# Rescheduling the adaLN modulation rows (fused multiply and sum on the Vector engine) and the first gate weight pair around the branch, gate and merge phases

A Trainium2 kernel in Tile, reviewed for correctness before it was run.

## The reference

~~~python
import jax
import jax.numpy as jnp
from jax import lax
import numpy as np
D_MODEL = 1024
BATCH = 1
SEQ = 512
DEPTH = 1
CTX_LEN = 256
GRID_W = 64
CHUNK = 64
EPS = 1e-6
GLA_HEADS = 4
GLA_DK = D_MODEL // 2
GLA_DV = D_MODEL
GLA_DK_HEAD = GLA_DK // GLA_HEADS
GLA_DV_HEAD = GLA_DV // GLA_HEADS
GLA_RANK = 16
GLA_TAU = 16.0
MLSTM_HEADS = 4
MLSTM_DK = D_MODEL // 2
MLSTM_DV = D_MODEL
MLSTM_DK_HEAD = MLSTM_DK // MLSTM_HEADS
MLSTM_DV_HEAD = MLSTM_DV // MLSTM_HEADS
MLSTM_CONV = 3
D_FF = -(-8 * D_MODEL // (3 * 256)) * 256
IN_SIZES = (GLA_DK, GLA_DK, GLA_DV, GLA_DV, 2 * GLA_RANK,
            MLSTM_DK, MLSTM_DK, MLSTM_DV, MLSTM_DV, 4 * MLSTM_HEADS,
            2 * D_MODEL)
N_IN = sum(IN_SIZES)
kernel_name = 'hybrid_gla_mlstm_prefix_dit_block'
def _rms_norm(x, g):
    xf = x.astype(jnp.float32)
    y = xf * lax.rsqrt(jnp.mean(xf * xf, axis=-1, keepdims=True) + EPS)
    return (y * g.astype(jnp.float32)).astype(x.dtype)
def _modulate(h, shift, scale):
    return h * (1 + scale) + shift
def _swiglu(u, w_in, w_out):
    a, b = jnp.split(u @ w_in, 2, axis=-1)
    return (jax.nn.silu(a) * b) @ w_out
def _split_cols(a):
    idx = [int(s) for s in np.cumsum(IN_SIZES)[:-1]]
    return jnp.split(a, idx, axis=-1)
def _heads(a, n):
    B, T, C = a.shape
    return a.reshape(B, T, n, C // n).transpose(0, 2, 1, 3)
def _head_rms_norm(h, g, dtype):
    h = h * lax.rsqrt(jnp.mean(h * h, axis=-1, keepdims=True) + EPS)
    B, H, T, d = h.shape
    return (h.transpose(0, 2, 1, 3).reshape(B, T, H * d) * g.astype(jnp.float32)).astype(dtype)
def _to_colmajor(a):
    B, T, C = a.shape
    rows = T // GRID_W
    return a.reshape(B, rows, GRID_W, C).swapaxes(1, 2).reshape(B, T, C)
def _from_colmajor(a):
    B, T, C = a.shape
    rows = T // GRID_W
    return a.reshape(B, GRID_W, rows, C).swapaxes(1, 2).reshape(B, T, C)
def _centred_conv(a, w, b):
    pad = MLSTM_CONV // 2
    T = a.shape[1]
    ap = jnp.pad(a, ((0, 0), (pad, pad), (0, 0)))
    return sum(ap[:, j:j + T] * w[j] for j in range(MLSTM_CONV)) + b
def _chunks(a):
    B, H, T = a.shape[:3]
    a = a.reshape((B, H, T // CHUNK, CHUNK) + a.shape[3:])
    return jnp.moveaxis(a, 2, 0)
def _unchunk(o, T):
    o = jnp.moveaxis(o, 0, 2)
    return o.reshape(o.shape[:2] + (T,) + o.shape[4:])
def _gla_scan(q, k, v, log_a, s0):
    mask = jnp.tril(jnp.ones((CHUNK, CHUNK), dtype=bool))
    def step(s, inp):
        qc, kc, vc, gc = inp
        b = jnp.cumsum(gc, axis=2)
        b_last = b[:, :, -1:, :]
        q_dec = qc * jnp.exp(b)
        scores = jnp.einsum('bhld,bhmd->bhlm', q_dec, kc * jnp.exp(-b))
        scores = jnp.where(mask, scores, 0.0)
        o = (jnp.einsum('bhlm,bhmv->bhlv', scores, vc)
             + jnp.einsum('bhld,bhdv->bhlv', q_dec, s))
        s_new = (jnp.exp(b_last[:, :, 0, :, None]) * s
                 + jnp.einsum('bhld,bhlv->bhdv', kc * jnp.exp(b_last - b), vc))
        return s_new, o
    s_fin, o = lax.scan(step, s0, tuple(_chunks(a) for a in (q, k, v, log_a)))
    return _unchunk(o, q.shape[2]), s_fin
def _mlstm_scan(q, k, v, log_i, log_f, state0):
    mask = jnp.tril(jnp.ones((CHUNK, CHUNK), dtype=bool))
    def step(carry, inp):
        c, nv, m = carry
        qc, kc, vc, ic, fc = inp
        b = jnp.cumsum(fc, axis=-1)
        log_intra = b[..., :, None] - b[..., None, :] + ic[..., None, :]
        log_intra = jnp.where(mask, log_intra, -jnp.inf)
        log_inter = b + m[..., None]
        m_q = jnp.maximum(log_inter, jnp.max(log_intra, axis=-1))
        w_intra = jnp.exp(log_intra - m_q[..., None]) * jnp.einsum('bhld,bhmd->bhlm', qc, kc)
        w_inter = jnp.exp(log_inter - m_q)
        num = (jnp.einsum('bhlm,bhmv->bhlv', w_intra, vc)
               + w_inter[..., None] * jnp.einsum('bhld,bhdv->bhlv', qc, c))
        den = jnp.sum(w_intra, axis=-1) + w_inter * jnp.einsum('bhld,bhd->bhl', qc, nv)
        h = num / jnp.maximum(jnp.abs(den), jnp.exp(-m_q))[..., None]
        b_last = b[..., -1]
        log_key = b_last[..., None] - b + ic
        m_new = jnp.maximum(b_last + m, jnp.max(log_key, axis=-1))
        w_key = jnp.exp(log_key - m_new[..., None])
        decay = jnp.exp(b_last + m - m_new)
        c_new = decay[..., None, None] * c + jnp.einsum('bhl,bhld,bhlv->bhdv', w_key, kc, vc)
        n_new = decay[..., None] * nv + jnp.einsum('bhl,bhld->bhd', w_key, kc)
        return (c_new, n_new, m_new), h
    state, h = lax.scan(step, state0, tuple(_chunks(a) for a in (q, k, v, log_i, log_f)))
    return _unchunk(h, q.shape[2]), state
def _flip_t(a):
    return jnp.flip(a, axis=2)
def _identity(a):
    return a
def _bidirectional(scan_fn, lat_dirs, ctx_dirs, init):
    outs_l, outs_c = [], []
    for d in range(2):
        flip = _flip_t if d == 1 else _identity
        o_c, st = scan_fn(*[flip(a) for a in ctx_dirs[d]], init)
        o_l, _ = scan_fn(*[flip(a) for a in lat_dirs[d]], st)
        outs_l.append(flip(o_l))
        outs_c.append(flip(o_c))
    return outs_l[0] + outs_l[1], outs_c[0] + outs_c[1]
def _gla_inputs(q, k, v, lr, w_up, b_dec):
    B, T, _ = q.shape
    q = _heads(q, GLA_HEADS).astype(jnp.float32) * GLA_DK_HEAD ** -0.5
    k = _heads(k, GLA_HEADS).astype(jnp.float32)
    v = _heads(v, GLA_HEADS).astype(jnp.float32)
    lr = lr.reshape(B, T, 2, GLA_RANK)
    z = jnp.einsum('btdr,drk->dbtk', lr, w_up) + b_dec[:, None, None, :]
    log_a = jax.nn.log_sigmoid(z.astype(jnp.float32)) / GLA_TAU
    return ((q, k, v, _heads(log_a[0], GLA_HEADS)),
            (q, k, v, _heads(log_a[1], GLA_HEADS)))
def _mlstm_inputs(q, k, v, gates, conv_w, conv_b, b_gate):
    qk = jax.nn.silu(_centred_conv(jnp.concatenate([q, k], axis=-1), conv_w, conv_b))
    q, k = jnp.split(qk, 2, axis=-1)
    q = _heads(q, MLSTM_HEADS).astype(jnp.float32)
    k = _heads(k, MLSTM_HEADS).astype(jnp.float32) * MLSTM_DK_HEAD ** -0.5
    v = _heads(v, MLSTM_HEADS).astype(jnp.float32)
    B, T, _ = gates.shape
    g = (gates.reshape(B, T, 4, MLSTM_HEADS) + b_gate).astype(jnp.float32)
    g = g.transpose(2, 0, 3, 1)
    return ((q, k, v, g[0], jax.nn.log_sigmoid(g[1])),
            (q, k, v, g[2], jax.nn.log_sigmoid(g[3])))
def _mixer(u, u_c, w_in, gla_w_up, gla_b_dec, gla_norm_g, conv_w, conv_b, b_gate,
           mlstm_norm_g, w_br_gla, w_br_mlstm, w_out, need_ctx):
    B = u.shape[0]
    p = _split_cols(u @ w_in)
    pc = _split_cols(u_c @ w_in)
    gla_lat = _gla_inputs(p[0], p[1], p[2], p[4], gla_w_up, gla_b_dec)
    gla_ctx = _gla_inputs(pc[0], pc[1], pc[2], pc[4], gla_w_up, gla_b_dec)
    s0 = jnp.zeros((B, GLA_HEADS, GLA_DK_HEAD, GLA_DV_HEAD), jnp.float32)
    o_l, o_c = _bidirectional(_gla_scan, gla_lat, gla_ctx, s0)
    cm = [_to_colmajor(p[j]) for j in (5, 6, 7, 9)]
    m_lat = _mlstm_inputs(*cm, conv_w, conv_b, b_gate)
    m_ctx = _mlstm_inputs(pc[5], pc[6], pc[7], pc[9], conv_w, conv_b, b_gate)
    st0 = (jnp.zeros((B, MLSTM_HEADS, MLSTM_DK_HEAD, MLSTM_DV_HEAD), jnp.float32),
           jnp.zeros((B, MLSTM_HEADS, MLSTM_DK_HEAD), jnp.float32),
           jnp.zeros((B, MLSTM_HEADS), jnp.float32))
    h_l, h_c = _bidirectional(_mlstm_scan, m_lat, m_ctx, st0)
    def merge(pp, o, h):
        y_gla = _head_rms_norm(o, gla_norm_g, u.dtype) * jax.nn.silu(pp[3])
        y_m = h * jax.nn.sigmoid(pp[8])
        gate_gla, gate_m = jnp.split(jax.nn.sigmoid(pp[10]), 2, axis=-1)
        y = gate_gla * (y_gla @ w_br_gla) + gate_m * (y_m @ w_br_mlstm)
        return y @ w_out
    mix = merge(p, o_l, _from_colmajor(_head_rms_norm(h_l, mlstm_norm_g, u.dtype)))
    mix_c = merge(pc, o_c, _head_rms_norm(h_c, mlstm_norm_g, u.dtype)) if need_ctx else None
    return mix, mix_c
def setup_inputs(seed: int = 0) -> dict:
    key = jax.random.key(seed)
    ks = jax.random.split(key, 24)
    def nrm(k, shape, scale):
        return jax.random.normal(k, shape, jnp.float32) * scale
    D, L = D_MODEL, DEPTH
    f_bias = jnp.stack([jnp.zeros((MLSTM_HEADS,), jnp.float32),
                        jnp.linspace(3.0, 6.0, MLSTM_HEADS, dtype=jnp.float32),
                        jnp.zeros((MLSTM_HEADS,), jnp.float32),
                        jnp.linspace(3.0, 6.0, MLSTM_HEADS, dtype=jnp.float32)])
    return {
        'x': nrm(ks[0], (BATCH, SEQ, D), 1.0),
        'c': nrm(ks[1], (BATCH, D), 1.0),
        'ctx': nrm(ks[2], (BATCH, CTX_LEN, D), 1.0),
        'c_ctx': nrm(ks[3], (D,), 1.0),
        'w_ada': nrm(ks[4], (L, D, 6 * D), D ** -0.5),
        'b_ada': nrm(ks[5], (L, 6 * D), 0.01),
        'norm1_g': 1.0 + nrm(ks[6], (L, D), 0.01),
        'w_in': nrm(ks[7], (L, D, N_IN), D ** -0.5),
        'gla_w_up': nrm(ks[8], (L, 2, GLA_RANK, GLA_DK), GLA_RANK ** -0.5),
        'gla_b_dec': nrm(ks[9], (L, 2, GLA_DK), 0.1),
        'gla_norm_g': 1.0 + nrm(ks[10], (L, GLA_DV), 0.01),
        'mlstm_conv_w': nrm(ks[11], (L, MLSTM_CONV, 2 * MLSTM_DK), MLSTM_CONV ** -0.5),
        'mlstm_conv_b': nrm(ks[12], (L, 2 * MLSTM_DK), 0.01),
        'mlstm_b_gate': nrm(ks[13], (L, 4, MLSTM_HEADS), 0.1) + f_bias,
        'mlstm_norm_g': 1.0 + nrm(ks[14], (L, MLSTM_DV), 0.01),
        'w_br_gla': nrm(ks[15], (L, GLA_DV, D), GLA_DV ** -0.5),
        'w_br_mlstm': nrm(ks[16], (L, MLSTM_DV, D), MLSTM_DV ** -0.5),
        'w_out': nrm(ks[17], (L, D, D), D ** -0.5),
        'norm2_g': 1.0 + nrm(ks[18], (L, D), 0.01),
        'w_ffn_in': nrm(ks[19], (L, D, 2 * D_FF), D ** -0.5),
        'w_ffn_out': nrm(ks[20], (L, D_FF, D), D_FF ** -0.5),
        'final_g': 1.0 + nrm(ks[21], (D,), 0.01),
    }
def reference(x, c, ctx, c_ctx, w_ada, b_ada, norm1_g, w_in, gla_w_up, gla_b_dec,
              gla_norm_g, mlstm_conv_w, mlstm_conv_b, mlstm_b_gate, mlstm_norm_g,
              w_br_gla, w_br_mlstm, w_out, norm2_g, w_ffn_in, w_ffn_out, final_g):
    h_ctx = ctx
    silu_c = jax.nn.silu(c)
    silu_cc = jax.nn.silu(c_ctx)
    for i in range(DEPTH):
        need_ctx = i + 1 < DEPTH
        mod = (silu_c @ w_ada[i] + b_ada[i])[:, None, :]
        mod_c = silu_cc @ w_ada[i] + b_ada[i]
        sh1, sc1, g1, sh2, sc2, g2 = jnp.split(mod, 6, axis=-1)
        sh1c, sc1c, g1c, sh2c, sc2c, g2c = jnp.split(mod_c, 6, axis=-1)
        u = _modulate(_rms_norm(x, norm1_g[i]), sh1, sc1)
        u_c = _modulate(_rms_norm(h_ctx, norm1_g[i]), sh1c, sc1c)
        mix, mix_c = _mixer(u, u_c, w_in[i], gla_w_up[i], gla_b_dec[i], gla_norm_g[i],
                            mlstm_conv_w[i], mlstm_conv_b[i], mlstm_b_gate[i], mlstm_norm_g[i],
                            w_br_gla[i], w_br_mlstm[i], w_out[i], need_ctx)
        x = x + g1 * mix
        x = x + g2 * _swiglu(_modulate(_rms_norm(x, norm2_g[i]), sh2, sc2),
                             w_ffn_in[i], w_ffn_out[i])
        if need_ctx:
            h_ctx = h_ctx + g1c * mix_c
            h_ctx = h_ctx + g2c * _swiglu(_modulate(_rms_norm(h_ctx, norm2_g[i]), sh2c, sc2c),
                                          w_ffn_in[i], w_ffn_out[i])
    return _rms_norm(x, final_g)
_first_inputs = setup_inputs
def setup_inputs(seed=0):
    import zlib
    import numpy as np
    out = dict(_first_inputs(seed))
    spreads = {}
    factors = {'b_ada': 3.35,
     'norm1_g': 8.0,
     'gla_b_dec': 2.745,
     'gla_norm_g': 8.0,
     'mlstm_conv_b': 8.0,
     'mlstm_norm_g': 8.0,
     'norm2_g': 7.98,
     'final_g': 5.403}
    for name, (base, spread) in spreads.items():
        noise = np.random.default_rng([zlib.crc32(name.encode()), seed]).standard_normal(out[name].shape)
        drawn = base * np.exp(spread * noise) if base else spread * noise
        out[name] = jnp.asarray(drawn.astype(out[name].dtype))
    for name, factor in factors.items():
        out[name] = (out[name] * factor).astype(out[name].dtype)
    return out
_narrow_inputs = setup_inputs
def setup_inputs(seed=0):
    out = dict(_narrow_inputs(seed))
    wider = {'gla_norm_g': 4.94,
     'mlstm_conv_w': 6.63,
     'mlstm_conv_b': 12.0,
     'mlstm_norm_g': 12.0,
     'norm2_g': 5.31,
     'final_g': 5.91}
    for name, times in wider.items():
        mean = out[name].mean()
        out[name] = (mean + times * (out[name] - mean)).astype(out[name].dtype)
    return out
_drawn_inputs = setup_inputs
def setup_inputs(seed=0):
    import zlib
    import numpy as np
    out = dict(_drawn_inputs(seed))
    spreads = {}
    factors = {'mlstm_conv_w': 6.271, 'mlstm_conv_b': 8.0, 'mlstm_norm_g': 3.42}
    for name, (base, spread) in spreads.items():
        noise = np.random.default_rng([zlib.crc32(name.encode()), seed]).standard_normal(out[name].shape)
        drawn = base * np.exp(spread * noise) if base else spread * noise
        out[name] = jnp.asarray(drawn.astype(out[name].dtype))
    for name, factor in factors.items():
        out[name] = (out[name] * factor).astype(out[name].dtype)
    return out
~~~

## The kernel before

This version passed the check below.

Parts that the change does not touch are left out, as marked.

~~~python
from contextlib import ExitStack
import numpy as np
import concourse.bass as bass
import concourse.tile as tile
from concourse import mybir
from concourse._compat import with_exitstack
F32 = mybir.dt.float32
F32R = mybir.dt.float32r
I32 = mybir.dt.int32
AF = mybir.ActivationFunctionType
ALU = mybir.AluOpType
PSUM = bass.MemoryType.PSUM
P = 128
D = 1024
SEQ = 512
CTX = 256
TOK = CTX + SEQ
NK = D // P
GRID_W = 64
ROWS = SEQ // GRID_W
CH = 128
NCH = TOK // CH
H = 4
DKH = 128
DVH = 256
TAU = 16.0
NFF = 22
EPS = 1e-6
BIG = 1e30
QSCALE = DKH ** -0.5
BLK = 1032
NRAW, NHI, NLO = 3, 4, 4
R_P3 = 0.6
W2A, W2B, M2 = 3, 2, (4, 1, 1, 0)
LOADS = """
    a10 a11 a30 c1 a12 c0 a13 a33 a32 a31 a20 w0 a21 a01 w1 x0 a22 x1 x2 a00 x3 a23 a02 a03
"""
WHOLE = "00 02 03 10 11 12 13 21 22 30 31 32"
ORDER = """
# ... lines 40 to 45 left out
TCARGS = dict(schedule_with_timeline_sim=True)
EW = NCH * (CH + 1)
V_BADA = 0
V_N1 = 48
V_N2 = 56
V_FIN = 64
V_GN = 72
V_MN = 80
V_CW = 88
V_CB = 112
V_BDEC = 120
V_BI = 128
V_BF = 129
NV = 130
@with_exitstack
def block_kernel(ctx: ExitStack, tc: tile.TileContext, a, out):
    nc = tc.nc
    vec, act, pool, pe, sync = nc.vector, nc.scalar, nc.gpsimd, nc.tensor, nc.sync
    cst = ctx.enter_context(tc.tile_pool(name="cst", bufs=1))
    wp = ctx.enter_context(tc.tile_pool(name="wp", bufs=1))
    bp = ctx.enter_context(tc.tile_pool(name="bp", bufs=1))
    sp = ctx.enter_context(tc.tile_pool(name="sp", bufs=1))
    pp = ctx.enter_context(tc.tile_pool(name="pp", bufs=1, space=PSUM))
    def blk(name, dt=F32):
        return bp.tile([P, BLK], dt, name=name, tag="blk", bufs=29)
    def mid(name):
        return bp.tile([P, EW], F32, name=name, tag="mid", bufs=8)
    def tmp(name, dt=F32):
        return bp.tile([P, 516], dt, name=name, tag="tmp", bufs=7)
    def psm(name):
        return pp.tile([P, 512], F32, name=name, tag="mm", bufs=4)
    def psx(name):
        return pp.tile([P, 512], F32, name=name, tag="mx", bufs=4)
    def small(name, n, bufs=2):
        return sp.tile([P, n], F32, name=name, tag=name, bufs=bufs)
    def vc(i, n=1):
        return vcol[:, i:i + n]
    def interleave(main, fill, rate=1.0):
        due, more = 0.0, True
        for _ in main:
            due += rate
            while more and due >= 1.0:
                due -= 1.0
                more = next(fill, StopIteration) is not StopIteration
        drain(fill)
    def chain(*gens):
        for g in gens:
            yield from g
    def drain(*gens):
        for g in gens:
            for _ in g:
                pass
    ones = cst.tile([P, P], F32, name="ones")
# ... lines 99 to 101 left out
    cc = cst.tile([P, NK, 2], F32, name="cc")
# ... lines 103 to 106 left out
    for n in LOADS.split():
# ... lines 108 to 112 left out
        elif n[0] == "w":
            raw = wp.tile([P, NK, P], F32, name="wraw", tag="wraw", bufs=NRAW)
# ... lines 115 to 121 left out
    vcol = cst.tile([P, NV], F32, name="vcol")
    act.dma_start(vcol, a["vec"])
    ident = cst.tile([P, P], F32, name="ident")
# ... lines 125 to 129 left out
    sel = cst.tile([P, 8], F32R, name="sel")
# ... lines 131 to 134 left out
    silc = cst.tile([P, NK, 4], F32, name="silc")
# ... lines 136 to 138 left out
    epsc = cst.tile([P, 1], F32, name="epsc")
    vec.memset(epsc, EPS)
    halfd = cst.tile([P, P], F32, name="halfd")
# ... lines 142 to 177 left out
    def wload(src, shape=(P, NK, P)):
        raw = wp.tile(list(shape), F32, name="wraw", tag="wraw", bufs=NRAW)
        sync.dma_start(raw[:, :src.shape[1]], src)
        return raw, src.shape[1]
    def wsplit(raw, n):
        hi = wp.tile(list(raw.shape), F32R, name="whi", tag="whi", bufs=NHI)
        lo = wp.tile(list(raw.shape), F32R, name="wlo", tag="wlo", bufs=NLO)
# ... lines 185 to 188 left out
    def wtile_blk(src):
# ... lines 190 to 195 left out
        return hi, lo
    def mm3(ps, wh, wl, xh, xl, first, last):
        pe.matmul(ps, lhsT=wh, rhs=xh, start=first, stop=False)
        pe.matmul(ps, lhsT=wh, rhs=xl, start=False, stop=False)
        pe.matmul(ps, lhsT=wl, rhs=xh, start=False, stop=last)
    s4 = cst.tile([P, NK, 2, 2], F32, name="s4")
    scr = cst.tile([P, NK, 4], F32R, name="scr")
# ... lines 203 to 220 left out
    lrg = [wp.tile([P, NK, P], F32R, name="whi", tag="whi", bufs=NHI),
           wp.tile([P, NK, P], F32R, name="wlo", tag="wlo", bufs=NLO)]
    gk0 = [wp.tile([P, NK, P], F32R, name="whi", tag="whi", bufs=NHI),
           wp.tile([P, NK, P], F32R, name="wlo", tag="wlo", bufs=NLO)]
# ... lines 225 to 233 left out
    def step(name):
# ... lines 235 to 267 left out
        elif op == "H":
            g, c = divmod(i, 10)
            hi = [bp.tile([P, EW], F32R, name="ahi", tag="mid", bufs=8)[:, :512] for _ in range(2)]
# ... lines 271 to 273 left out
        elif op == "L":
# ... lines 275 to 277 left out
            lo = wp.tile([P, NK, P], F32R, name="alo", tag=tag, bufs=n).rearrange("p k c -> p (k c)")
# ... lines 279 to 315 left out
        elif op in ("uh", "ch"):
            hi, lo, src, bc, scale, shift = mod_args(op, i)
            act.activation(hi, st_[f"{op[0]}t{i}"], AF.Identity, bias=shift)
        elif op in ("ul", "cl"):
            hi, lo, src, bc, scale, shift = mod_args(op, i)
# ... lines 321 to 333 left out
    rmask = cst.tile([P, EW], F32, name="rmask")
# ... lines 335 to 395 left out
    e64 = cst.tile([P, 8, NCH], F32, name="e64")
    gl = cst.tile([P, 8, NCH], F32, name="gl")
# ... lines 398 to 475 left out
    CHAIN = ((0, 1, 2, 3, 4, 5), (1, 0, 5, 4, 3, 2))
    rrb = blk("rrb", F32R)
    gcol = cst.tile([P, NCH, 8], F32, name="gcol")
    wkc = cst.tile([P, NCH, 8], F32, name="wkc")
    emq = cst.tile([P, 4, 8], F32, name="emq")
    decb = cst.tile([P, 8, NCH], F32, name="decb")
    mcb = cst.tile([P, 8, NCH], F32, name="mcb")
    c6 = cst.tile([64, 6, NCH], F32, name="c6")
    def rev(ap):
        return ap[:, ::-1]
    def mlstm_rows():
        R = slice(0, 64)
# ... lines 488 to 580 left out
    def gla_mix(h0, gv, go):
        hs_ = (h0, h0 + 1)
        am, T = {}, {}
        for h in hs_:
            a2 = blk(f"a2_{h}")
            for d in range(2):
# ... lines 587 to 593 left out
                s3 = s.rearrange("p (c t) -> p c t", t=CH)
                pool.affine_select(s3, s3, [[0, 4], [sgn, CH]], ALU.is_ge, 0.0, base=0, channel_multiplier=-sgn)
                vec.tensor_tensor(qd[dh], qd[dh], cbc(gl[:, dh, 1 + d:5 + d], 4), op=ALU.mult)
            am[h] = a2[:, 0:512]
# ... lines 598 to 627 left out
        for t in range(4):
# ... lines 629 to 636 left out
            for x in range(2):
                jk = tmp("jk")[:, :DVH]
                act.activation(jk, og[:, x * DVH:(x + 1) * DVH], AF.Square, accum_out=ssq[:, 2 * t + x:2 * t + x + 1])
            yield
        head_norm(ssq, go, "g")
# ... lines 642 to 675 left out
    def mlstm_mix(h0, mv, mo):
        hs_ = (h0, h0 + 1)
        pm, qs = {}, {}
        for h in hs_:
# ... lines 680 to 685 left out
            for d in range(2):
                dh = d * 4 + h
                one = sel[:, dh:dh + 1].to_broadcast([P, P])
                psd = psx("ps_D")
                pe.matmul(psd, lhsT=one, rhs=rrb[:, :SEQ], start=True, stop=True)
                pm[dh] = pmb[:, d * 512:(d + 1) * 512]
                qs[dh] = qsb[:, d * 512:(d + 1) * 512]
                for t in range(4):
                    s = slice(t * CH, (t + 1) * CH)
                    vec.tensor_scalar(pm[dh][:, s], psd[:, s], gcol[:, 2 + t, dh:dh + 1], 0.0, op0=ALU.add, op1=ALU.min)
                act.activation(pm[dh], pm[dh], AF.Exp)
                sgn = 1 if d == 0 else -1
                p3_ = pm[dh].rearrange("p (c t) -> p c t", t=CH)
                pool.affine_select(p3_, p3_, [[0, 4], [sgn, CH]], ALU.is_ge, 0.0, base=0, channel_multiplier=-sgn)
                for t in range(4):
                    s = slice(t * CH, (t + 1) * CH)
                    act.activation(qs[dh][:, s], psd[:, s], AF.Exp, bias=mcb[:, dh, 2 + t:3 + t])
                vec.tensor_tensor(pm[dh], pss, pm[dh], op=ALU.mult)
                vec.tensor_tensor(qs[dh], qs[dh], mq[h], op=ALU.mult)
                yield
        kw = {}
        def keys(cs, dirs):
            ps = psx("ps_mkT")
            for x in range(4):
                h, c = h0 + x // 2, cs[x % 2]
                pe.transpose(ps[:, x * P:(x + 1) * P], mk[h][:, c * CH:(c + 1) * CH], ident)
            for dd in dirs:
                t = tmp("kw")
                for x in range(2):
                    d = dd if dd is not None else x
                    dst = t[:, :512].rearrange("p (h c t) -> p h c t", h=2, t=P)[:, :, x]
                    src = ps.rearrange("p (h c t) -> p h c t", h=2, t=P)[:, :, x]
                    wk = wkc[:, cs[x], 4 * d + h0:4 * d + h0 + 2]
                    vec.tensor_tensor(dst, src, wk.unsqueeze(2).to_broadcast([P, 2, P]), op=ALU.mult)
                    for h in hs_:
                        o = (h - h0) * 256 + x * P
                        kw[(4 * d + h, cs[x])] = t[:, o:o + P]
        ssq = small("ssq", 8)
        prev, seen = {}, set()
        for i in range(5):
            if i == 0:
                keys((0, 1), (0, 1))
            elif i == 2:
                keys((2, 5), (None,))
            elif i == 3:
                keys((3, 4), (0, 1))
            cn = [mid(f"cn{h}_{i}") for h in hs_]
            for x in range(4):
                h, d = h0 + x // 2, x % 2
                dh, c = 4 * d + h, CHAIN[d][i]
                ps = psx("ps_mU")
                pe.matmul(ps[:, :257], lhsT=kw[(dh, c)], rhs=mv[c][:, h - h0, :], start=True, stop=True)
                cur = cn[x // 2][:, d * 257:d * 257 + 257]
                if i == 0:
                    act.copy(cur, ps[:, :257])
                else:
                    vec.scalar_tensor_tensor(cur, prev[dh], decb[:, dh, c:c + 1], ps[:, :257],
                                             op0=ALU.mult, op1=ALU.add)
                prev[dh] = cur
            yield
            if i == 0:
                continue
            for x in range(4):
                h, d = h0 + x // 2, x % 2
                dh, t = 4 * d + h, CHAIN[d][i + 1] - 2
                s = slice(t * CH, (t + 1) * CH)
                ps = psx("ps_h")
                pe.matmul(ps[:, :257], lhsT=pm[dh][:, s], rhs=mv[2 + t][:, h - h0, :], start=True, stop=False)
                pe.matmul(ps[:, :257], lhsT=qs[dh][:, s], rhs=prev[dh], start=False, stop=True)
                dn = small("dn", 2, 4)
                vec.scalar_tensor_tensor(dn[:, 0:1], ps[:, 256:257], -1.0, emq[:, t, dh:dh + 1],
                                         op0=ALU.mult, op1=ALU.max)
                vec.tensor_tensor(dn[:, 0:1], ps[:, 256:257], dn[:, 0:1], op=ALU.max)
                vec.reciprocal(dn[:, 1:2], dn[:, 0:1])
                o = (t % 2) * 512 + (h - h0) * DVH
                o = mo[t // 2][:, o:o + DVH]
                if (h, t) not in seen:
                    seen.add((h, t))
                    act.activation(o, ps[:, :DVH], AF.Copy, scale=dn[:, 1:2])
                else:
                    vec.scalar_tensor_tensor(o, ps[:, :DVH], dn[:, 1:2], o, op0=ALU.mult, op1=ALU.add)
                    jk = tmp("jk")[:, :DVH]
                    q_ = 2 * t + h - h0
                    act.activation(jk, o, AF.Square, accum_out=ssq[:, q_:q_ + 1])
            yield
        head_norm(ssq, mo, "m")
        yield
    def rowmaj(ap):
        return ap.rearrange("p (c r) -> p r c", r=ROWS)
    def r3(ap):
        return ap.rearrange("p (r c) -> p r c", c=GRID_W)
    def gate(wsrc, func, dst, perm):
        w = wtile(wsrc)
        ps = psm("ps_g")
        proj(w, ps)
        if perm:
            act.activation(r3(dst), rowmaj(ps), func)
        else:
            act.activation(dst, ps, func)
    def halves(n, nm):
        bl_ = [blk(f"{nm}{i}") for i in range((n + 1) // 2)]
        return [bl_[i // 2][:, (i % 2) * 512:(i % 2) * 512 + 512] for i in range(n)]
    def to_feat(o_pairs, gate_, v0, nm):
        ys = []
        drain(feat_gen(o_pairs, gate_, v0, nm, ys))
        return ys
    def feat_gen(o_pairs, gate_, v0, nm, ys):
        for j in range(8):
            ps = psx("ps_t" + nm)
            for t in range(4):
                o = (t % 2) * 512 + (j % 4) * P
                pe.transpose(ps[:, t * P:(t + 1) * P], o_pairs[j // 4][t // 2][:, o:o + P], ident)
            y = tmp("yf")[:, :512]
            vec.scalar_tensor_tensor(y, ps, vc(v0 + j), gate_[j], op0=ALU.mult, op1=ALU.mult)
            yb_ = blk(f"y{nm}{j}", F32R)
            split(yb_[:, 0:512], yb_[:, 512:1024], y)
            ys.append((yb_[:, 0:512], yb_[:, 512:1024]))
            yield
    ws = v_loads(a["wgv"], 0)
    gv = v_alloc(False, "g0")
    interleave(chain(gla_decay(0), gate_rows(), gla_decay(1)),
               v_proj(ws, gv, False, lambda: gq.update({0: wtile_blk(a["wgq"][0])})))
    drain(gla_qk(0), gla_qk(1))
    go = [[blk(f"go{p_}{i}") for i in range(2)] for p_ in range(1)]
    interleave(gla_mix(0, gv, go[0]), chain(gla_decay(2), gla_qk(2), gla_decay(3), gla_qk(3)))
    ws = v_loads(a["wgv"], 1)
    gv = v_alloc(False, "g1")
    go.append([])
    vp, rows, mix = v_proj(ws, gv, False), mlstm_rows(), gla_mix(2, gv, go[1])
    for _ in range(NCH - 1):
        next(vp)
        next(rows, None)
    for _ in range(2):
        next(mix)
    drain(vp, rows)
    ucm = []
    for k in range(NK):
        t = blk(f"ucm{k}", F32R)
        for i, cp in enumerate((act.copy if k % 3 else vec.tensor_copy, vec.tensor_copy)):
            s = slice(512 * i, 512 * i + 512)
            cp(t[:, s].rearrange("p (c r) -> p c r", r=ROWS),
               ub[k][:, s].bitcast(F32).rearrange("p (r c) -> p c r", c=GRID_W))
        ucm.append(t)
    ub[:] = ucm
    go[1] += [blk(f"go1{i}") for i in range(2)]
    interleave(mix, chain(mlstm_qk(0), mlstm_qk(1)))
    ws = v_loads(a["wmv"], 0)
    mv = v_alloc(True, "m0")
    drain(v_proj(ws, mv, True))
    mo = [[blk(f"mo0{i}") for i in range(2)]]
    interleave(mlstm_mix(0, mv, mo[0]), chain(mlstm_qk(2), mlstm_qk(3)))
    ws = v_loads(a["wmv"], 1)
    mv = v_alloc(True, "m1")
    drain(v_proj(ws, mv, True))
    mo.append([blk(f"mo1{i}") for i in range(2)])
    p3 = halves(8, "p3_")
    def p3_gen():
        for j in range(8):
            gate(a["wp3"][j], AF.Silu, p3[j], True)
            yield
    interleave(mlstm_mix(2, mv, mo[1]), p3_gen(), R_P3)
    yg = to_feat(go, p3, V_GN, "g")
    crow = blk("crow")[:, :D]
    sync.dma_start(crow, a["crow"].partition_broadcast(P))
    act.activation(crow, crow, AF.Silu)
    ada = cst.tile([P, 32], F32, name="ada")
    def ada_rows():
        for j in range(32):
            wr = blk("wr")[:, :D]
            sync.dma_start(wr, a["wada_b"][:, j, :])
            pool.tensor_tensor(wr, wr, crow, op=ALU.mult)
            act.activation(wr, wr, AF.Identity, accum_out=ada[:, j:j + 1])
            yield
    def mm_tile(w, ps, ys, s=slice(0, 512)):
        for k in range(NK):
            mm3(ps, w[0][:, k, :], w[1][:, k, :], ys[k][0][:, s], ys[k][1][:, s], k == 0, k == NK - 1)
    ya = halves(8, "ya_")
    def branch_a():
        for j in range(8):
            gate(a["wp10"][j], AF.Sigmoid, ya[j], True)
            w = wtile(a["wbg"][j])
            ps = psm("ps_br")
            mm_tile(w, ps, yg)
            vec.tensor_tensor(ya[j], ps, ya[j], op=ALU.mult)
            yield
    def prod(ps, w, x, first):
        if len(x) == 2:
            x = [[z[:, k * 256:k * 256 + 256] for z in x] for k in range(4)]
        for k in range(4):
            c = slice(k * P, k * P + P)
            for i, (y, z) in enumerate(((0, 0), (0, 1), (1, 0))):
                pe.matmul(ps[:, :256], lhsT=w[y][:, c], rhs=x[k][z], start=first and k + i == 0,
                          stop=k == 3 and i == 2, skip_group_check=not first)
    def flat(t):
        return t.rearrange("p k c -> p (k c)")
    class Pair:
        def __init__(self, src, j):
            self.j = j
            self.raw = [flat(wload(src[2 * j + i])[0]) for i in range(2)]
            self.b11, self.b21 = self.raw[0][:, :512], self.raw[0][:, 512:]
            self.b12, self.b22 = self.raw[1][:, :512], self.raw[1][:, 512:]
            self.g = {}
        def sums(self):
            self.t21, self.t34 = blk("t21")[:, :1024], blk("t34")[:, :1024]
            self.t2, self.t1 = self.t21[:, :512], self.t21[:, 512:]
            self.t3, self.t4 = self.t34[:, :512], self.t34[:, 512:]
        def t(self, n):
            o, p_, q_ = {1: (self.t1, self.b11, self.b12), 2: (self.t2, self.t1, self.b22),
                         3: (self.t3, self.b12, self.b22), 4: (self.t4, self.t2, self.b21)}[n]
            vec.tensor_tensor(o, p_, q_, op=ALU.add)
        def hi(self, n, early=False):
            if n == 4:
                g4 = blk("g4", F32R)
                h, l, src = (g4[:, :512],), (g4[:, 512:1024],), (self.b22,)
            elif early:
                src = {1: lambda: (self.b11, self.b21), 2: lambda: (self.t2, self.t1)}[n]()
                h, l = ([bp.tile([P, EW], F32R, name=f"e{n}", tag="mid", bufs=8)[:, :512] for _ in range(2)]
                        for _ in range(2))
            else:
                src = ({1: lambda: self.raw[0], 2: lambda: self.t21, 3: lambda: self.t34}[n](),)
                h = (flat(wp.tile([P, NK, P], F32R, name=f"g{n}h", tag="whi", bufs=NHI)),)
                l = (flat(wp.tile([P, NK, P], F32R, name=f"g{n}l", tag="wlo", bufs=NLO)),)
            self.g[n] = (h, l, src)
            for x, y in zip(h, src):
                act.copy(x, y)
        def lo(self, n):
            for h, l, src in zip(*self.g[n]):
                vec.tensor_tensor(l, src, h.bitcast(F32), op=ALU.subtract)
        def half(self, n, i=0):
            if len(self.g[n][0]) > 1 or n == 4:
                return self.g[n][0][i], self.g[n][1][i]
            return self.g[n][0][0][:, 512 * i:512 * i + 512], self.g[n][1][0][:, 512 * i:512 * i + 512]
    MAN = {mybir.EngineType.PE, mybir.EngineType.DVE, mybir.EngineType.Activation}
    A, B = slice(0, 256), slice(256, 512)
    gs = {}
    su = {}
    def s_gen():
        def part(k, s):
            return ub[k][:, :1024].bitcast(F32).rearrange("p (h t) -> p h t", h=2)[:, :, s]
        units = []
        for i in range(8):
            t = bp.tile([P, EW], F32R, name="su", tag="mid", bufs=8)
            units += [t[:, 256 * n:256 * n + 256] for n in range(3)]
        f, f3 = blk("sf")[:, :1024], blk("sf3")[:, :1024]
        gs[3] = f3
        def diff(o, x, y):
            d = tmp("sd")[:, :512].rearrange("p (h t) -> p h t", h=2)
            vec.tensor_tensor(d, x, y, op=ALU.subtract)
            vec.tensor_tensor(o, d[:, 0], d[:, 1], op=ALU.add)
        def halve(n):
            su[n] = [(units.pop(0), units.pop(0)) for _ in range(4)]
            for k in range(4):
                act.copy(su[n][k][0], f[:, 256 * k:256 * k + 256])
                vec.tensor_tensor(su[n][k][1], f[:, 256 * k:256 * k + 256], su[n][k][0].bitcast(F32), op=ALU.subtract)
        for k in range(4):
            diff(f[:, 256 * k:256 * k + 256], part(k, B), part(k + 4, B))
            yield
        halve(1)
        yield
        for k in range(4):
            diff(f3[:, 256 * k:256 * k + 256], part(k, A), part(k, B))
            yield
        for n, o, op in ((2, 0, ALU.subtract), (5, 4, ALU.add)):
            for k in range(4):
                for h in range(2):
                    c = f[:, 256 * k:256 * k + 256]
                    vec.tensor_tensor(c, c, part(k + o, A)[:, h], op=op)
                yield
            halve(n)
            yield
    def s3_split():
        su[3] = [(ub[k][:, 256:512], ub[k][:, 768:1024]) for k in range(4)]
        for k in range(4):
            c = gs[3][:, 256 * k:256 * k + 256]
            act.copy(su[3][k][0], c)
            vec.tensor_tensor(su[3][k][1], c, su[3][k][0].bitcast(F32), op=ALU.subtract)
    def gate_slot(w, nx, late, o0, o1):
        U11, U12, U22 = ([(ub[k][:, s], ub[k][:, slice(s.start + 512, s.stop + 512)]) for k in range(k0, k0 + 4)]
                         for k0, s in ((0, A), (4, A), (4, B)))
        X, Y, Z = psm("ps_X"), psm("ps_Y"), psx("ps_Z")
        e1, e2, cc = tmp("e1"), tmp("e2"), tmp("cc")
        p1, u2, q5, u3 = e1[:, :256], e1[:, 256:512], e2[:, :256], e2[:, 256:512]
        prod(X, w.half(1), U11, True)
        late()
        act.copy(p1, X[:, :256])
        if nx:
            nx.sums()
            nx.t(1)
            nx.t(3)
            nx.t(2)
            nx.hi(1)
            nx.t(4)
        prod(Y, w.half(1, 1), U12, True)
        vec.tensor_tensor(p1, Y[:, :256], p1, op=ALU.add)
        if nx:
            nx.lo(1)
            nx.hi(2)
        prod(X, w.half(2), su[2], False)
        act.copy(u2, X[:, :256])
        act.activation(o0[:, A], p1, AF.Sigmoid)
        if nx:
            nx.hi(4)
            nx.lo(2)
        prod(Z, w.half(2, 1), su[1], True)
        act.copy(q5, Z[:, :256])
        if nx:
            nx.hi(3)
            nx.lo(4)
        prod(X, w.half(3), su[3], False)
        act.copy(u3, X[:, :256])
        if nx:
            nx.lo(3)
        vec.tensor_tensor(cc[:, B], q5, u3, op=ALU.subtract)
        prod(Z, w.half(4), su[5], False)
        vec.tensor_tensor(cc[:, A], Z[:, :256], u2, op=ALU.subtract)
        prod(X, w.half(3, 1), U22, False)
        def end():
            act.activation(o0[:, B], X[:, :256], AF.Sigmoid)
            act.activation(o1, cc[:, :512], AF.Sigmoid)
        return end
    interleave(branch_a(), chain(ada_rows(), s_gen()), 6.5)
    vec.tensor_tensor(ada, ada, vc(V_BADA + 16, 32), op=ALU.add)
    g1c, sh2c, sc2c, g2c = (ada[:, 8 * i:8 * i + 8] for i in range(4))
    a2c = cst.tile([P, 8], F32, name="a2c")
    vec.scalar_tensor_tensor(a2c, sc2c, 1.0, vc(V_N2, 8), op0=ALU.add, op1=ALU.mult)
    p8, pbs, ym = [], [], []
    feat = feat_gen(mo, p8, V_MN, "m", ym)
    s3_split()
    w = Pair(a["wp8"], 0)
    w.sums()
    for n in (1, 3, 2, 4):
        w.t(n)
    for n in (1, 2, 3, 4):
        w.hi(n)
        w.lo(n)
    with tc.manual_schedule(engines=MAN):
        late = lambda: None
        for j in range(8):
            t = blk(f"gt{j}")
            o = [t[:, 0:512], t[:, 512:1024]]
            (p8 if j < 4 else pbs).extend(o)
            nx = None
            if j < 7:
                nx = Pair(a["wp8"], j + 1) if j < 3 else Pair(a["wp10"], j + 1)
            late = gate_slot(w, nx, late, *o)
            if 4 < j < 7:
                next(feat)
                next(feat)
            w = nx
        late()
    drain(feat)
    yb = []
    for j in range(8):
        pb = pbs[j]
        w = wtile(a["wbm"][j])
        ps = psm("ps_br")
        mm_tile(w, ps, ym)
        vec.tensor_tensor(pb, ps, pb, op=ALU.mult)
        y = tmp("yf")[:, :512]
        vec.tensor_tensor(r3(y), rowmaj(pb), r3(ya[j]), op=ALU.add)
        t = blk(f"yb{j}", F32R)
        split(t[:, 0:512], t[:, 512:1024], y)
        yb.append((t[:, 0:512], t[:, 512:1024]))
    x1, x1t = [], []
    for i in range(4):
        t = blk(f"x1_{i}")
        x1t.append(t)
        sync.dma_start(t[:, :1024], a["x"][:, 2 * i:2 * i + 2, :])
        x1 += [t[:, 0:512], t[:, 512:1024]]
    def resid(ps, j, s, gcol_):
        vec.scalar_tensor_tensor(x1[j][:, s], ps, gcol_[:, j:j + 1], x1[j][:, s], op0=ALU.mult, op1=ALU.add)
    ww = [wtile_blk(a["wo"][j]) for j in range(4, 8)]
    for j in range(4):
        w = wtile(a["wo"][j])
        ps = psm("ps_wo")
        mm_tile(w, ps, yb)
        resid(ps, j, slice(0, 512), g1c)
    wff = [wtile(a["wfi"][i]) for i in range(4)]
    hf = []
    def h_alloc(j):
        if j < 14:
            if j % 2 == 0:
                st_["hb"] = blk(f"hf{j}")
            hf.append(st_["hb"][:, (j % 2) * 512:(j % 2) * 512 + 512])
        else:
            hf.append(mid(f"hf{j}")[:, :512])
    def wo_half(j, s, acc, k0=0, k1=NK, ps=None):
        ps = ps if ps is not None else psm("ps_wo")
        for k in range(k0, k1):
            mm3(ps[:, :256], ww[j - 4][0][:, k, :], ww[j - 4][1][:, k, :], yb[k][0][:, s], yb[k][1][:, s],
                k == 0, k == NK - 1)
        if k1 == NK:
            resid(ps[:, :256], j, s, g1c)
            sq = tmp("sq")[:, :256]
            act.activation(sq, x1[j][:, s], AF.Square)
            if j < 7:
                vec.tensor_tensor(acc, acc, sq, op=ALU.add)
            return sq
        return ps
    uf, a_hi, a_lo = [], [], []
    def mod2(h, bc):
        s = (A, B)[h]
        due = []
        def lo():
            i_, c_ = due.pop(0)
            vec.tensor_tensor(a_lo[i_][:, c_], uf[i_][:, c_], a_hi[i_][:, c_].bitcast(F32), op=ALU.subtract)
        for k in range(NK):
            i, c = 2 * h + k // 4, slice((k % 4) * 256, (k % 4) * 256 + 256)
            if k % 4 == 0:
                uf.append(blk(f"uf{i}"))
                a_hi.append(blk(f"ah{i}", F32R))
                a_lo.append(blk(f"al{i}", F32R))
            vec.scalar_tensor_tensor(uf[i][:, c], x1[k][:, s], a2c[:, k:k + 1], bc, op0=ALU.mult, op1=ALU.mult)
            act.activation(uf[i][:, c], uf[i][:, c], AF.Identity, bias=sh2c[:, k:k + 1])
            if k in (4, 6):
                lo()
            if k % 2:
                c = slice((k % 4 - 1) * 256, (k % 4 + 1) * 256)
                act.copy(a_hi[i][:, c], uf[i][:, c])
                due.append((i, c))
            yield
        lo()
        lo()
        yield
    def steps(g, n):
        for _ in range(n):
            next(g, None)
    def ff_k(pss, ts, k, h):
        i, c = 2 * h + k // 4, slice((k % 4) * 256, (k % 4) * 256 + 256)
        for ps, w in zip(pss, ts):
            mm3(ps[:, :256], w[0][:, k, :], w[1][:, k, :], a_hi[i][:, c], a_lo[i][:, c], k == 0, k == NK - 1)
    def swiglu_half(pa, pb, j, s):
        sl = tmp("sl")[:, s]
        act.activation(sl, pa, AF.Silu)
        vec.tensor_tensor(hf[j][:, s], sl, pb, op=ALU.mult)
    sb = {}
    def s_sum(n):
        a11, a12, a21, a22 = (u[:, :1024] for u in uf)
        o, p_, q_, op = {1: (a22, a21, a22, ALU.subtract), 3: (a21, a11, a21, ALU.subtract),
                         2: (a11, a22, a11, ALU.subtract), 5: (a12, a12, a11, ALU.add)}[n]
        vec.tensor_tensor(o, p_, q_, op=op)
        sb[n] = (o, blk(f"s{n}h", F32R)[:, :1024], blk(f"s{n}l", F32R)[:, :1024])
    def s_hi(n):
        act.copy(sb[n][1], sb[n][0])
    def s_lo(n):
        vec.tensor_tensor(sb[n][2], sb[n][0], sb[n][1].bitcast(F32), op=ALU.subtract)
    def pair_slot(w, nx, late, first=False):
        j = w.j
        h_alloc(j)
        X, Y, Z = psm("ps_X"), psm("ps_Y"), psx("ps_Z")
        e1, e2, sl, cc = tmp("e1"), tmp("e2"), tmp("sl"), tmp("cc")
        p1, u2, q5, u3 = e1[:, :256], e1[:, 256:512], e2[:, :256], e2[:, 256:512]
        prod(X, w.half(1), A11, True)
        if not first:
            late()
        act.copy(p1, X[:, :256])
        if nx:
            nx.sums()
            nx.t(1)
            nx.t(3)
            nx.t(2)
            if not first:
                nx.hi(1)
            nx.t(4)
        prod(Y, w.half(1, 1), A12, True)
        vec.tensor_tensor(p1, Y[:, :256], p1, op=ALU.add)
        if nx and not first:
            nx.lo(1)
            nx.hi(2)
        prod(X, w.half(2), sb[2][1:], False)
        act.copy(u2, X[:, :256])
        if not first:
            act.activation(sl[:, A], p1, AF.Silu)
        if nx and not first:
            nx.hi(4)
            nx.lo(2)
        prod(Z, w.half(2, 1), sb[1][1:], True)
        act.copy(q5, Z[:, :256])
        if nx and not first:
            nx.hi(3)
            nx.lo(4)
        prod(X, w.half(3), sb[3][1:], False)
        act.copy(u3, X[:, :256])
        if first:
            nx.hi(1)
            act.activation(sl[:, A], p1, AF.Silu)
            late()
            nx.hi(2)
            nx.lo(1)
            nx.hi(4)
            nx.hi(3)
            nx.lo(2)
            nx.lo(4)
        if nx:
            nx.lo(3)
        vec.tensor_tensor(cc[:, B], q5, u3, op=ALU.subtract)
        prod(Z, w.half(4), sb[5][1:], False)
        vec.tensor_tensor(cc[:, A], Z[:, :256], u2, op=ALU.subtract)
        prod(X, w.half(3, 1), A22, False)
        def end():
            act.activation(sl[:, B], X[:, :256], AF.Silu)
            vec.tensor_tensor(hf[j], sl[:, :512], cc[:, :512], op=ALU.mult)
        return end
    accs = [tmp(f"acc2{i}")[:, :256] for i in range(2)]
    for i, s in enumerate((A, B)):
        for j in range(4):
            sumsq_step(accs[i], x1[j][:, s], j)
    with tc.manual_schedule(engines=MAN):
        act.activation(junk, ones[:, 0:1], AF.Abs_reciprocal_sqrt)
        for j in range(4, 8):
            last = wo_half(j, A, accs[0])
        ps = wo_half(4, B, accs[1], 0, W2A)
        m = mod2(0, inv_rms(part_sum(accs[0], last)))
        steps(m, M2[0])
        wo_half(4, B, accs[1], W2A, NK, ps)
        steps(m, M2[1])
        wo_half(5, B, accs[1])
        steps(m, M2[2])
        wo_half(6, B, accs[1])
        steps(m, M2[3])
        w2 = Pair(a["wfi"], 2)
        w2.sums()
        w2.t(1)
        w2.hi(1, True)
        w2.t(2)
        last = wo_half(7, B, accs[1])
        drain(m)
        w2.hi(2, True)
        w2.t(3)
# ... lines 1215 to 1220 left out
        for k in range(W2B, NK):
            ff_k(pss, wff, k, 0)
        drain(m)
        A11, A12, A22 = ((a_hi[i], a_lo[i]) for i in (0, 1, 3))
        h_alloc(0)
# ... lines 1226 to 1256 left out
        for j in range(2, NFF):
            nx = Pair(a["wfi"], j + 1) if j + 1 < NFF else None
            late = pair_slot(w, nx, late, j == 2)
            w = nx
        late()
    hs = []
    for j in range(NFF):
        t = blk(f"h{j}", F32R)
        act.copy(t[:, :512], hf[j])
        (pool if j % 4 == 3 else vec).tensor_tensor(t[:, 512:1024], hf[j], t[:, :512].bitcast(F32), op=ALU.subtract)
        hs.append((t[:, :512], t[:, 512:1024]))
    def ffn_out(ps, ws, s):
# ... lines 1269 to 1312 left out
def _layout(x, c, ctx, c_ctx, w_ada, b_ada, norm1_g, w_in, gla_w_up, gla_b_dec, gla_norm_g,
# ... lines 1314 to 1328 left out
    r["cc"] = np.ascontiguousarray(np.stack([feat(np.asarray(c)[0]), feat(c_ctx)], axis=-1))
    r["crow"] = np.ascontiguousarray(np.asarray(c)[0])
    wa = w_ada[:, :2048].reshape(NK, P, 2, 4, 256)
    r["wada_a"] = np.ascontiguousarray(wa.transpose(3, 1, 0, 2, 4)).reshape(4, P, NK, 512)
# ... lines 1333 to 1344 left out
    r["wmv"] = vpieces(w_in[:, 4128:5152])
    r["wp8"] = tiles(w_in[:, 5152:6176])
    r["wp10"] = tiles(w_in[:, 6192:8240])
    wup = np.zeros((3, 2, 16, 2, 4, P), f)
# ... lines 1349 to 1388 left out
def kernel(**inputs):
# ... lines 1390 to 1394 left out
    for name, v in lay.items():
        arrays[f"in_{name}"] = v
        aps[name] = nc.dram_tensor(f"in_{name}", v.shape, mybir.dt.from_np(v.dtype), kind="ExternalInput").ap()
    out = nc.dram_tensor("out_0", (P, NK, SEQ), F32, kind="ExternalOutput").ap()
# ... lines 1399 to 1404 left out
~~~

## The change

The 32 modulation dot products move from a GpSimd multiply plus a ScalarE accumulating pass to one Vector `scalar_tensor_tensor` with `accum_out`. They are spread out: ten and then eight rows run under `branch_a`, and the last fourteen run two per trip in the `yb` loop. The operand sums for the gates go first in the filler. The first `wp8` weight pair is loaded and half split during `branch_a`, so the hand-scheduled gate slots can start sooner.

~~~diff
--- before.py
+++ after.py
@@ -852,10 +852,9 @@
     def ada_rows():
         for j in range(32):
             wr = blk("wr")[:, :D]
             sync.dma_start(wr, a["wada_b"][:, j, :])
-            pool.tensor_tensor(wr, wr, crow, op=ALU.mult)
-            act.activation(wr, wr, AF.Identity, accum_out=ada[:, j:j + 1])
+            vec.scalar_tensor_tensor(wr, wr, 1.0, crow, op0=ALU.mult, op1=ALU.mult, accum_out=ada[:, j:j + 1])
             yield
     def mm_tile(w, ps, ys, s=slice(0, 512)):
         for k in range(NK):
             mm3(ps, w[0][:, k, :], w[1][:, k, :], ys[k][0][:, s], ys[k][1][:, s], k == 0, k == NK - 1)
@@ -1002,21 +1001,33 @@
         def end():
             act.activation(o0[:, B], X[:, :256], AF.Sigmoid)
             act.activation(o1, cc[:, :512], AF.Sigmoid)
         return end
-    interleave(branch_a(), chain(ada_rows(), s_gen()), 6.5)
+    rows = ada_rows()
+    first = Pair(a["wp8"], 0)
+    def first_prep():
+        first.sums()
+        for n in (1, 3, 2, 4):
+            first.t(n)
+            yield
+        for n in (1, 2):
+            first.hi(n)
+            first.lo(n)
+            yield
+    def some(g, n):
+        for _ in range(n):
+            next(g)
+            yield
+    interleave(branch_a(), chain(s_gen(), some(rows, 10), first_prep(), some(rows, 8)), 5.5)
     vec.tensor_tensor(ada, ada, vc(V_BADA + 16, 32), op=ALU.add)
     g1c, sh2c, sc2c, g2c = (ada[:, 8 * i:8 * i + 8] for i in range(4))
     a2c = cst.tile([P, 8], F32, name="a2c")
     vec.scalar_tensor_tensor(a2c, sc2c, 1.0, vc(V_N2, 8), op0=ALU.add, op1=ALU.mult)
     p8, pbs, ym = [], [], []
     feat = feat_gen(mo, p8, V_MN, "m", ym)
     s3_split()
-    w = Pair(a["wp8"], 0)
-    w.sums()
-    for n in (1, 3, 2, 4):
-        w.t(n)
-    for n in (1, 2, 3, 4):
+    w = first
+    for n in (4, 3):
         w.hi(n)
         w.lo(n)
     with tc.manual_schedule(engines=MAN):
         late = lambda: None
@@ -1037,8 +1048,9 @@
     yb = []
     for j in range(8):
         pb = pbs[j]
         w = wtile(a["wbm"][j])
+        drain(some(rows, 2 if j < 7 else 0))
         ps = psm("ps_br")
         mm_tile(w, ps, ym)
         vec.tensor_tensor(pb, ps, pb, op=ALU.mult)
         y = tmp("yf")[:, :512]
~~~

## The check

The check is the build for the chip, then a run in the instruction-level simulator with its race detector on. The run must end, and the outputs must be finite and agree with the reference within bounds. The ways it can end:

A. it passes
B. a data race: two accesses to the same memory (SBUF, PSUM or DRAM) that nothing orders, a PSUM bank conflict among them
C. a semaphore race: a wait that different increments can meet, or an increment or clear that is not ordered with a wait and can change what the wait sees
D. deadlock or hang: instructions wait on each other for ever, whether the build finds the cycle, the simulator stops, or the run times out
E. NaN or inf turns up in an output or on the way
F. wrong values: finite, but they differ from the reference by more than the check allows
G. a read of memory that was never written or still holds another tile's data, or an access out of bounds
H. the build refuses the kernel: no space, an operand or instruction that the hardware rules do not allow, or a check of the builder such as low-precision accumulation
I. the chip stops the program with an error

## The review, before the run

**Row count and order.** `ada_rows` yields 32 times, once per column of `ada`. The filler runs `some(rows, 10)` and `some(rows, 8)`, so 18 columns (0..17) are traced before `interleave` returns. `drain(some(rows, 2 if j < 7 else 0))` adds 7 × 2 = 14, for a total of 32. No `next(g)` runs past the end.

**Consumers of `ada`.** Directly after the interleave stands `vec.tensor_tensor(ada, ada, vc(V_BADA + 16, 32), op=ALU.add)`, unchanged and over all 32 columns. Tile derives dependencies from trace order, so this add waits only for rows 0..17. Columns 18..31 have no earlier writer: `ada` is a fresh `cst` tile with no memset and its own name. The simulator holds NaN there.

The slices are `g1c` = 0..7, `sh2c` = 8..15, `sc2c` = 16..23 and `g2c` = 24..31. The first two are complete. `sc2c` has only columns 16 and 17.

`a2c` is then computed at once from `sc2c`, so `a2c[:, 2:8]` is NaN. No later line recomputes it. Rows 18..31 later overwrite their `ada` columns, ordered behind the add, but without `b_ada`. `g2c` is therefore finite and lacks its bias, while `a2c` stays NaN.

`mod2` uses `a2c[:, k:k + 1]` for every `k`. For k = 2..7, `uf` becomes NaN, and so do `a_hi`, `a_lo`, the FFN contraction and the output. Nothing masks this. Even with zeros in the unwritten bytes, six scale columns and all of `g2c` would be wrong.

**Could the late rows still come first?** No. They are traced after the add and write bytes the add has read and written. Tile keeps that WAR/WAW order.

**`blk` slots (29).**
- End of the interleave: `ub` 8, `yg` 8, `mo` 4, `ya` 4, `crow` 1, `sf3` 1, `t21`/`t34` 2 make 28, with `sf` already dead. One slot remains for `wr`, so rows serialise but progress.
- Gate slot j = 6, with `crow` now kept alive: `ub` 8, `mo` 4, `ya` 4, `crow` 1, `gt1..6` 6, `ym` 2, two `g4`, `t21`/`t34` 2 make 29. This is tight but fits, as far as the visible code shows.

**`wraw` (3), `whi`/`wlo` (4 each).** `first` holds two raw tiles during `branch_a`, leaving one for its sequential `wtile` calls. The early `hi(1)` and `hi(2)` take two of the four split slots. `hi(3)` takes a third afterwards, the same state as before on entry to slot 0.

**`first_prep`.** `t` runs in order 1, 3, 2, 4, so `t1` exists before `t2` and `t2` before `t4`. `hi(1)` reads raw 0 and `hi(2)` reads `t21`, both ready. `hi(4)` and `hi(3)` follow after the interleave.

**`s_gen` moved first.** It only reads `ub`. `s3_split` still overwrites parts of `ub` after all `proj` reads are traced. The eight `su` tiles fill `mid` as before.

**Fused row.** `wr` is written in place at equal addresses in fp32, `crow` is a full `[P, 1024]` broadcast, and `accum_out` is one fp32 column. The accumulated sum should match the old `Identity` pass up to rounding. Builder support for `accum_out` on this operation cannot be confirmed from the visible code, which leaves a small build risk.

**Races and semaphores.** All touched tiles go through Tile, and the gate slots' manual schedule does not touch `ada`. PSUM use is unchanged.

**Least trusted place:** the full-width bias add and `a2c` placed before rows 18..31. The root is a read of never-written columns. Such memory is filled with NaN rather than refused, so the failure should be reported as NaN, though a message naming the uninitialised read is possible.

A 2%, B 1%, C 1%, D 3%, E 53%, F 3%, G 33%, H 4%, I 0%

Forecast: E

## The result

The version read memory that it had not written, or went out of bounds.

~~~text
RuntimeError: Attempt to read data for sbuf tensor ada_3776 (id: 486) accessed memory that's partially uninitialized
~~~

## The repair

A later version passed the same check. Against the failing version:

~~~diff
--- before.py
+++ after.py
@@ -1003,36 +1003,32 @@
             act.activation(o1, cc[:, :512], AF.Sigmoid)
         return end
     rows = ada_rows()
     first = Pair(a["wp8"], 0)
     def first_prep():
         first.sums()
         for n in (1, 3, 2, 4):
             first.t(n)
             yield
-        for n in (1, 2):
+        for n in (1, 2, 4):
             first.hi(n)
             first.lo(n)
             yield
     def some(g, n):
         for _ in range(n):
             next(g)
             yield
-    interleave(branch_a(), chain(s_gen(), some(rows, 10), first_prep(), some(rows, 8)), 5.5)
-    vec.tensor_tensor(ada, ada, vc(V_BADA + 16, 32), op=ALU.add)
-    g1c, sh2c, sc2c, g2c = (ada[:, 8 * i:8 * i + 8] for i in range(4))
-    a2c = cst.tile([P, 8], F32, name="a2c")
-    vec.scalar_tensor_tensor(a2c, sc2c, 1.0, vc(V_N2, 8), op0=ALU.add, op1=ALU.mult)
+    interleave(branch_a(), chain(s_gen(), some(rows, 16), first_prep()), 5.5)
     p8, pbs, ym = [], [], []
     feat = feat_gen(mo, p8, V_MN, "m", ym)
     s3_split()
     w = first
-    for n in (4, 3):
+    for n in (3,):
         w.hi(n)
         w.lo(n)
     with tc.manual_schedule(engines=MAN):
         late = lambda: None
         for j in range(8):
             t = blk(f"gt{j}")
             o = [t[:, 0:512], t[:, 512:1024]]
             (p8 if j < 4 else pbs).extend(o)
             nx = None
@@ -1043,27 +1039,31 @@
                 next(feat)
                 next(feat)
             w = nx
         late()
     drain(feat)
     yb = []
     for j in range(8):
         pb = pbs[j]
         w = wtile(a["wbm"][j])
-        drain(some(rows, 2 if j < 7 else 0))
+        drain(some(rows, 2))
         ps = psm("ps_br")
         mm_tile(w, ps, ym)
         vec.tensor_tensor(pb, ps, pb, op=ALU.mult)
         y = tmp("yf")[:, :512]
         vec.tensor_tensor(r3(y), rowmaj(pb), r3(ya[j]), op=ALU.add)
         t = blk(f"yb{j}", F32R)
         split(t[:, 0:512], t[:, 512:1024], y)
         yb.append((t[:, 0:512], t[:, 512:1024]))
+    vec.tensor_tensor(ada, ada, vc(V_BADA + 16, 32), op=ALU.add)
+    g1c, sh2c, sc2c, g2c = (ada[:, 8 * i:8 * i + 8] for i in range(4))
+    a2c = cst.tile([P, 8], F32, name="a2c")
+    vec.scalar_tensor_tensor(a2c, sc2c, 1.0, vc(V_N2, 8), op0=ALU.add, op1=ALU.mult)
     x1, x1t = [], []
     for i in range(4):
         t = blk(f"x1_{i}")
         x1t.append(t)
         sync.dma_start(t[:, :1024], a["x"][:, 2 * i:2 * i + 2, :])
         x1 += [t[:, 0:512], t[:, 512:1024]]
     def resid(ps, j, s, gcol_):
         vec.scalar_tensor_tensor(x1[j][:, s], ps, gcol_[:, j:j + 1], x1[j][:, s], op0=ALU.mult, op1=ALU.add)
     ww = [wtile_blk(a["wo"][j]) for j in range(4, 8)]
~~~

## Which parts matter

Each of these was run through the same check:

- only the part of the repair at lines 1012 to 1012 (from `for n in (1, 2):`) of the failing version: read memory that it had not written, or went out of bounds, as before
- only the part of the repair at lines 1052 to 1052 (from `drain(some(rows, 2 if j < 7 else 0))`) of the failing version: was refused by the build ("RuntimeError: generator raised StopIteration /   line 1412, in kernel: block_kernel(tc, aps, out) /   line 1052, in block_kernel: drain(some(rows, 2))")
- only the part of the repair at lines 1061 to 1061 (from `x1, x1t = [], []`) of the failing version: read memory that it had not written, or went out of bounds, as before
- the repair without its part at lines 1020 to 1024 (from `interleave(branch_a(), chain(s_gen(), some(rows, 10), first_prep(), so`) of the failing version: was refused by the build ("RuntimeError: generator raised StopIteration /   line 1416, in kernel: block_kernel(tc, aps, out) /   line 1052, in block_kernel: drain(some(rows, 2))")
- the repair without its part at lines 1029 to 1029 (from `for n in (4, 3):`) of the failing version: passed the check
- the repair without its part at lines 1052 to 1052 (from `drain(some(rows, 2 if j < 7 else 0))`) of the failing version: read memory that it had not written, or went out of bounds, as before

## Why

**The fault.** `ada_rows` writes one column of `ada` per trip, through `accum_out=ada[:, j:j + 1]`, and has 32 trips. The filler `chain(s_gen(), some(rows, 10), first_prep(), some(rows, 8))` takes 10 + 8 = 18 of them. `interleave` ends with `drain(fill)`, so exactly columns 0..17 have a writer when it returns.

The next statement is `vec.tensor_tensor(ada, ada, vc(V_BADA + 16, 32), op=ALU.add)`, which reads all 32 columns. Columns 18..31 get their sums only in the later `yb` loop, by `drain(some(rows, 2 if j < 7 else 0))`, 7 × 2 = 14 rows. `ada` is a fresh `cst` tile with no memset in the printed code.

Dependencies follow the order in which the code is traced. The add therefore waits for the 18 earlier rows and not for the 14 later ones, which must instead wait for the add. The message names `ada` and calls it "partially uninitialized". It does not name the instruction, but the add is the first full-width reader and it rewrites every column, so it is the reader that can meet unwritten bytes.

In the version before, all 32 rows ran in the filler ahead of the same add. The change moved rows past the add and left the add in place.

**What the repair does.** Three parts work together:
- The part at the `interleave` line sets the early share to `some(rows, 16)`. It also removes the early add, the slices and `a2c`.
- `drain(some(rows, 2))` in all eight trips supplies the other 16.
- The add, the slices and `a2c` come back after the `yb` loop, in front of the first printed uses of `g1c`, `a2c` and `sh2c`; no use of `g2c` is printed.

The add now follows 16 + 16 = 32 rows.

**What the runs of parts show.**
- Only the re-inserted add: the early add is still there, and the failure is unchanged.
- The repair without `drain(some(rows, 2))`: 16 + 14 = 30 rows come before the moved add, columns 30 and 31 are unwritten, and the same kind of failure returns. Moving the add is not enough unless every row precedes it.
- Only `drain(some(rows, 2))`, or the repair without the `interleave` part: 18 + 16 = 34 rows are asked of 32. The first seven trips bring the total to 32, so the eighth trip's first `next(g)` finds the generator empty. This gives "generator raised StopIteration".

The changes to `for n in (1, 2):` and `for n in (4, 3):` only move the split of operand 4 earlier. The first alone does not help, and the repair passes without the second. They have nothing to do with the fault.

This is a cure. Every column has its sum before the bias is added, and `a2c` is made from complete scales. A memset of `ada` would only silence the read: `a2c[:, 2:8]` would lack its sums and columns 18..31 their bias (not run).

**What is not settled.** Keeping the 18 + 14 split and only moving the add, slices and `a2c` behind the loop also gives 32 rows by the count. It was not run, because the `interleave` part holds both the new count and the removal.

## On a chip

Yes: by the order of the code, `a2c[:, 2:8]` would be made from whatever bytes lie in `ada`, and the later rows would overwrite columns 18..31 without the `b_ada` bias, so the output would be wrong. This rests on the code; what a chip leaves in unwritten SBUF is not shown, and nothing shown says that a chip would report the read.

## The review in hindsight

The review named the cause but chose E instead of G. It counted 18 rows before the unchanged full-width add and 14 after it, saw that `ada` has no memset, and closed the escape that the late rows might run first. That count decided it, and the part runs confirm the arithmetic.

The step that went wrong is: "Such memory is filled with NaN rather than refused, so the failure should be reported as NaN". It assumed that the NaN would be met before the read itself was objected to. The tool stopped at the read, naming the tensor.

The review allowed that "a message naming the uninitialised read is possible" and gave it 33%. Its own root sentence, "a read of never-written columns", describes G. The code does not show which report comes first, but the read comes before anything made from it.

## What to carry to other kernels

When a producer loop is split so that part of its trips move later, find every reader of the whole result and count the trips traced ahead of it; the reader has to move behind the last one. Where the shares are fixed counts taken by a bare `next(g)`, with no closing drain of the generator, they must add up to the trip count exactly: here 30 of 32 left two columns unwritten and failed at a read, while 34 made the generator run dry at build. A full-width read of a tile that is filled column by column may be reported at the read itself, before any NaN is seen downstream.
